# A change to a kernel

A Trainium2 kernel in raw Bass. Each change is traced through the code before it is run; then its result is given, and at the end why.

## The inputs

From the reference program:

~~~python
D_MODEL = 1024
BATCH = 1
SEQ = 256
DEPTH = 1
DEC_BATCH = 1
DEC_SEQ = 1024
PAST_LEN = 256
GRID_W = 64
EPS = 1e-6
D_HY = 512
HY_SHORT = 3
N_BANDS = 8
FILT_EMB = 1 + 2 * N_BANDS
FILT_HID = 64
DECAY_SLOW = -math.log(1e-2) / 1.5
DECAY_FAST = -math.log(1e-2) / 0.3
D_FN = 512
N_FN_GROUPS = 4
FN_GROUP = D_FN // N_FN_GROUPS
D_RG = 1024
N_RG_BLOCKS = 8
RG_BLOCK = D_RG // N_RG_BLOCKS
RG_CONV = 4
RG_C = 8.0
D_FF = -(-8 * D_MODEL // (3 * 256)) * 256
D_IN = 3 * D_HY + D_FN + 2 * D_RG + 3 * D_MODEL
SPLITS = (3 * D_HY, 3 * D_HY + D_FN, 3 * D_HY + D_FN + D_RG, 3 * D_HY + D_FN + 2 * D_RG)
kernel_name = 'hybrid_hyena_fnet_rglru_prefix_step'
_drawn_inputs = setup_inputs
def setup_inputs(seed: int = 0) -> dict:
    key = jax.random.key(seed)
    ks = iter(jax.random.split(key, 48))
    def nrm(shape, scale):
        return jax.random.normal(next(ks), shape, jnp.float32) * scale
    D = D_MODEL
    lam_u = jax.random.uniform(next(ks), (DEPTH, 2, D_RG), jnp.float32, 0.9, 0.999)
    return {
        'x_prompt': nrm((BATCH, SEQ, D), 1.0),
        'x_sample': nrm((DEC_BATCH, DEC_SEQ, D), 1.0),
        'c': nrm((DEC_BATCH, D), 1.0),
        'state_rglru': nrm((DEC_BATCH, DEPTH, 2, D_RG), 0.5),
        'c_ctx': nrm((D,), 1.0),
        'norm1_g': 1.0 + nrm((DEPTH, D), 0.02),
        'norm2_g': 1.0 + nrm((DEPTH, D), 0.02),
        'w_ada': nrm((DEPTH, D, 6 * D), 0.5 * D ** -0.5),
        'b_ada': nrm((DEPTH, 6 * D), 0.01),
        'w_in': nrm((DEPTH, D, D_IN), D ** -0.5),
        'hy_conv_w': nrm((DEPTH, HY_SHORT, 3 * D_HY), HY_SHORT ** -0.5),
        'hy_conv_b': nrm((DEPTH, 3 * D_HY), 0.01),
        'hy_f_w1': nrm((DEPTH, FILT_EMB, FILT_HID), FILT_EMB ** -0.5),
        'hy_f_b1': nrm((DEPTH, FILT_HID), 0.1),
        'hy_f_w2': nrm((DEPTH, FILT_HID, FILT_HID), FILT_HID ** -0.5),
        'hy_f_b2': nrm((DEPTH, FILT_HID), 0.1),
        'hy_f_w3': nrm((DEPTH, FILT_HID, 4 * D_HY), FILT_HID ** -0.5),
        'hy_f_freq': 1.0 + nrm((DEPTH, FILT_HID), 0.1),
        'hy_bias': nrm((DEPTH, 2, D_HY), 0.1),
        'w_a': nrm((DEPTH, D_HY, D), D_HY ** -0.5),
        'w_b': nrm((DEPTH, D_FN, D), D_FN ** -0.5),
        'rg_conv_w': nrm((DEPTH, RG_CONV, D_RG), RG_CONV ** -0.5),
        'rg_conv_b': nrm((DEPTH, D_RG), 0.01),
        'rg_wr': nrm((DEPTH, 2, N_RG_BLOCKS, RG_BLOCK, RG_BLOCK), RG_BLOCK ** -0.5),
        'rg_br': nrm((DEPTH, 2, D_RG), 0.01),
        'rg_wi': nrm((DEPTH, 2, N_RG_BLOCKS, RG_BLOCK, RG_BLOCK), RG_BLOCK ** -0.5),
        'rg_bi': nrm((DEPTH, 2, D_RG), 0.01),
        'rg_lam': jnp.log(lam_u) - jnp.log1p(-lam_u),
        'w_c': nrm((DEPTH, D_RG, D), D_RG ** -0.5),
        'w_o': nrm((DEPTH, D, D), D ** -0.5),
        'w_gu': nrm((DEPTH, D, 2 * D_FF), D ** -0.5),
        'w_down': nrm((DEPTH, D_FF, D), D_FF ** -0.5),
        'final_g': 1.0 + nrm((D,), 0.02),
    }
def setup_inputs(seed=0):
    import zlib
    import numpy as np
    out = dict(_drawn_inputs(seed))
    spreads = {}
    factors = {'state_rglru': 8.0,
     'norm1_g': 3.687,
     'norm2_g': 8.0,
     'rg_br': 29.325,
     'rg_bi': 26.166,
     'final_g': 7.554,
     'rg_conv_b': 6.258}
    for name, (base, spread) in spreads.items():
        noise = np.random.default_rng([zlib.crc32(name.encode()), seed]).standard_normal(out[name].shape)
        drawn = base * np.exp(spread * noise) if base else spread * noise
        out[name] = __import__('jax').numpy.asarray(drawn.astype(out[name].dtype))
    for name, factor in factors.items():
        out[name] = (out[name] * factor).astype(out[name].dtype)
    return out
~~~

## The kernel

This version passes the check below. Parts that the changes do not touch are left out, as marked.

~~~python
import math
from contextlib import ExitStack
import numpy as np
import concourse.bass as bass
from concourse import mybir
F32 = mybir.dt.float32
F32R = mybir.dt.float32r
ALU = mybir.AluOpType
ACT = mybir.ActivationFunctionType
AX_X = mybir.AxisListType.X
P = 128
D = 1024
KD = D // P
LAT, CTX = 1024, 256
T = LAT + CTX
NL, NC = LAT // P, CTX // P
NT = NL + NC
PIECES = [(0, 512, 0), (512, 1024, 0), (1024, 1280, 1)]
# ... lines 19 to 24 left out
RG_C = 8.0
FILT_EMB, FILT_HID = 17, 64
FH = 9 + 3
# ... lines 28 to 35 stand in the diff
V_HY = V_BADA + 48
V_LAM = V_HY + 64
# ... lines 38 to 40 left out
R_CONV, R_CONVB, R_BR, R_BI, R_ST = 512, 516, 517, 519, 521
R_ALL = 523
TILES_L1, TILES_L2, TILES_L3 = 16, 16, 24
TILES_A, TILES_C, TILES_O = 4, 8, 8
# ... lines 45 to 151 left out
        self.eng, self.sem, self.n = eng, sem, 0
# ... lines 153 to 161 left out
    def add(self, ins):
        ins.then_inc(self.sem, 1)
        self.n += 1
    def settle(self):
        if self.n:
            self.eng.wait_ge(self.sem, self.n)
# ... lines 168 to 175 left out
    def add(self, out, a, b):
        self.chain.loose(self.dve.tensor_tensor(out, a, b, ALU.add))
# ... lines 178 to 185 left out
class MixUnits:
    def __init__(self, base, units):
        self.base, self.units = list(base), units
    def uses(self, b):
        return len([j for j in range(self.units) if j % MIX_BANKS == b])
    def bank(self, j):
        return j % MIX_BANKS
    def nth(self, it, j):
        b = j % MIX_BANKS
        return it * self.uses(b) + (self.base[b] + j // MIX_BANKS)
    def after(self, passes):
        return [self.base[b] + passes * self.uses(b) for b in range(MIX_BANKS)]
# ... lines 198 to 227 left out
def build_program(nc, dr):
    ctx = ExitStack()
    with ctx:
        def sem(name):
            return ctx.enter_context(nc.semaphore(name))
        def sb(stack, name, shape, dt=F32):
            return stack.enter_context(nc.sbuf_tensor(name, shape, dt))
# ... lines 235 to 240 stand in the diff
        mod = sb(ctx, "mod", [P, 48, 2])
        norm_a = sb(ctx, "norm_a", [P, KD, 2])
        fin = sb(ctx, "fin", [P, KD, 2])
        ones = sb(ctx, "ones", [P, P])
        eps = sb(ctx, "eps", [P, 1])
# ... lines 246 to 249 left out
        sp_w = sb(ctx, "sp_w", [P, 6, 2 * KD])
# ... lines 251 to 254 left out
        banks = ctx.enter_context(nc.psum_tensor("ps", [P, 8 * 512], F32))
        ps = [banks[:, 512 * b:512 * b + 512] for b in range(8)]
        fwd_stack = ExitStack()
        fwd = sb(fwd_stack, "fwd", [P, FH, 3, P])
        filt_ada = sb(fwd_stack, "filt_ada", [P, T])
        h2f = filt_ada[:, :]
# ... lines 261 to 280 stand in the diff
        decay = sb(st, "decay", [P, NT, P])
        w3 = sb(st, "w3", [P, 2 * P])
        taps = sb(st, "taps", [P, NT, 2, P])
        tsum = sb(st, "tsum", [P, NT, P])
# ... lines 285 to 288 left out
        taps_sq_b = kstage[:, 0:2 * NT, :]
        st.close()
        st = ExitStack()
# ... lines 292 to 301 left out
        st = ExitStack()
# ... lines 303 to 310 left out
        st = ExitStack()
# ... lines 312 to 322 left out
        st.close()
        low_stack = ExitStack()
# ... lines 325 to 327 left out
        st = ExitStack()
        side = [sb(st, f"side{s}", [P, T]) for s in range(2)]
# ... lines 330 to 337 stand in the diff
        act_hi = sb(st, "act_hi", [P, 2, T], F32R)
        act_lo = sb(st, "act_lo", [P, 2, T], F32R)
        st.close()
        low_stack.close()
        st = ExitStack()
        wf_hi = list(w_hi) + [sb(st, f"wf_hi{s}", [P, D], F32R) for s in range(2, 6)]
        wf_lo = list(w_lo) + [sb(st, f"wf_lo{s}", [P, D], F32R) for s in range(2, 6)]
        sil = [sb(st, f"sil{s}", [P, 512]) for s in range(2)]
        a32 = [sb(st, f"a32_{s}", [P, 512]) for s in range(2)]
        st.close()
# ... lines 348 to 356 stand in the diff
        fn_const_in, fn_in, hy_const_in = sem("fn_const_in"), sem("fn_in"), sem("hy_const_in")
        v_in, xg_in, k_in = sem("v_in"), sem("xg_in"), sem("k_in")
# ... lines 359 to 365 left out
        proj_done = [sem(f"proj_done{b}") for b in range(3)]
        proj_free = [sem(f"proj_free{b}") for b in range(3)]
        mix_done = [sem(f"mix_done{b}") for b in range(MIX_BANKS)]
        mix_free = [sem(f"mix_free{b}") for b in range(MIX_BANKS)]
        act_step, dve_step = sem("act_step"), sem("dve_step")
        pool_step = sem("pool_step")
        consts_set = sem("consts_set")
        csilu_set = sem("csilu_set")
        arg_ready = sem("arg_ready")
        sin_ready = sem("sin_ready")
        ada_row_ready = sem("ada_row_ready")
        mod_ready = sem("mod_ready")
        sp_ready = sem("sp_ready")
# ... lines 379 to 384 stand in the diff
        taps_ready, taps_sq = sem("taps_ready"), sem("taps_sq")
        ss_ready = sem("ss_ready")
# ... lines 387 to 402 left out
        f_free = [sem(f"f_free{b}") for b in range(8)]
        ahi_ready, act_ready = sem("ahi_ready"), sem("act_ready")
# ... lines 405 to 414 stand in the diff
        u2 = MixUnits(u1_last.after(1), 12 + 5 + 3 + 12)
        RG_UNIT, FN1_UNIT, FN2_UNIT = (0, 12 + 5 + 3), 12, 12 + 5
        u3 = MixUnits(u2.after(KD // 2), 2 * (3 + 6 + 5))
        out_base = u3.after(CH)
        NORM_BANKS = (1, 2, 3)
        def mix(b):
            return ps[FIRST_MIX + b]
# ... lines 422 to 431 left out
        def _(sp):
            def load_tile(t, slot):
                sp.dma_start(w_raw[slot][:], stream[t]).then_inc(raw_in[slot], 16)
# ... lines 435 to 467 stand in the diff
                sp.dma_start(decay[:], dr["decay"][i]).then_inc(decay_in, 16)
            def l1_pass(i, last):
# ... lines 470 to 472 left out
                    load_taps(i + 1)
                sp.wait_ge(hy_conved, 2 * i + 2)
# ... lines 475 to 481 stand in the diff
                sp.dma_start(dr["hy_s"][2 * i + 1], hout[1][:]).then_inc(hy_stored[1], 16)
                sp.wait_ge(k_ready, i + 1)
                sp.dma_start(dr["k_s"][i], kstage[:]).then_inc(k_stored, 16)
            load_taps(0)
# ... lines 486 to 492 stand in the diff
            sp.dma_start(fn_t[:], dr["fn_t"]).then_inc(fn_const_in, 16)
            def l2_pair(m, last):
                sp.wait_ge(zb_stored, 16 * m + 16)
                sp.dma_start(fn_u[:], dr["hy_s"][m + 12]).then_inc(fn_in, 16)
                for s in range(2):
# ... lines 498 to 503 left out
                    if s == 1:
                        sp.wait_ge(mix_free[u2.bank(FN2_UNIT + 2)], u2.nth(m, FN2_UNIT + 2) + 1)
                        sp.dma_start(dr["zb_s"][m], fn_y).then_inc(zb_stored, 16)
                    if last and s:
                        sp.wait_ge(zb_stored, 16 * (1 + CH))
                        sp.dma_start(ident3[:], dr["ident"]).then_inc(hy_const_in, 16)
                        sp.dma_start(fwd3[:], dr["fwd"]).then_inc(hy_const_in, 16)
# ... lines 511 to 521 left out
            def load_z(n, src):
                buf, loaded, _, splits = raw_z(n)
# ... lines 524 to 526 left out
            def l3_pass(c, last):
                t = 6 * c + L3_TILE0
                for order in range(2):
# ... lines 530 to 535 left out
                    for g in range(3):
# ... lines 537 to 539 left out
                        for b in range(3):
                            sp.wait_ge(proj_free[b], t + (j + 2))
# ... lines 542 to 591 left out
        def _(pool):
# ... lines 593 to 617 left out
            for q in range(FFN_TILES):
                if q < 2:
                    pool.wait_ge(proj_done[2], OUT_TILE0 + 1 + 31 + q)
# ... lines 621 to 628 left out
        def _(pe):
# ... lines 630 to 634 left out
            def projection(use, ws, xs, cols, made=None, pieces=(0, 1, 2)):
                for b in pieces:
                    a, e, _ = PIECES[b]
                    pe.wait_ge(proj_free[b], use)
                    for k, (w, x) in enumerate(zip(ws, xs)):
                        if made:
                            pe.wait_ge(made, len(xs) * b + k + 1)
                        ins = split_product(ps[b][:, 0:e - a], [w[0][:, cols[k]], w[1][:, cols[k]]],
                                            [x[0][:, a:e], x[1][:, a:e]], k == 0, k == len(ws) - 1)
                    ins.then_inc(proj_done[b], 1)
# ... lines 645 to 649 left out
            def mix_unit(units, it, j):
                b = units.bank(j)
                pe.wait_ge(mix_free[b], units.nth(it, j))
                return mix(b), mix_done[b]
            def ada_row_unit(units, it, j, slots, loads):
                out, done = mix_unit(units, it, j)
                for n, slot in enumerate(slots):
                    pe.wait_ge(ada_in[slot], loads)
                    for k in range(KD):
                        g = k % QUADS
                        ins = mm(out[QUAD * g:QUAD * g + QUAD, n * 256:(n + 1) * 256], csilu[:, k, :],
                                 ada_w[slot][:, k * 256:(k + 1) * 256], start=k < QUADS, stop=k >= KD - QUADS)
                ins.then_inc(done, 1)
            def ada_turn_unit(units, it, j, rows, at, width):
                out, done = mix_unit(units, it, j)
                pe.wait_ge(ada_row_ready, rows)
                for q in range(width // P):
# ... lines 667 to 698 stand in the diff
                for s in range(4):
                    q = 4 * block_j + s
                    o = out[:, s * P:(s + 1) * P]
                    re, im = a_buf[:, q, :], a_buf[:, IMAG_AT[q], :] if HAS_IMAG[q] else None
                    terms = [(0, re), (1, im)] if not imag else [(2, re), (0, im)]
                    terms = [x for x in terms if x[1] is not None]
# ... lines 705 to 711 stand in the diff
                    banks_of = [mix_unit(units, it, j0 + j) for j in group]
                    for s in range(2):
                        for half, j in enumerate(group):
                            out, done = banks_of[half]
                            tile = 2 * j + s
                            rows = slice(half * FILT_HID, (half + 1) * FILT_HID)
                            ins = mm(out[:, s * 256:(s + 1) * 256], h2f[rows, tile * P:(tile + 1) * P], w3[rows, :],
                                     start=True, stop=True)
# ... lines 720 to 726 stand in the diff
                projection_tile(2 * i + 1, 1)
                out, done = mix_unit(units, it, 4)
                pe.wait_ge(ss_ready, i + 1)
                for seq in range(2):
                    ins = mm(out[:, 2 * seq:2 * seq + 2], ss_k[:, seq, :], ones[:, 0:2], start=True, stop=True)
                ins.then_inc(done, 1)
# ... lines 733 to 739 stand in the diff
            projection_tile(0, 0, h_ready)
            taps_units(u_taps, 0, 0, 16)
# ... lines 742 to 744 left out
            def fnet_channels(c):
                pe.wait_ge(fn_const_in, 32)
                pe.wait_ge(fna_ready, c + 1)
                for j in range(5):
                    out, done = mix_unit(u2, c, FN1_UNIT + j)
                    for s in range(2):
# ... lines 751 to 759 left out
                        for n, (place, m) in enumerate(terms):
                            ins = mm(o, fn_a[:, place, :], fn_ch[:, m:m + 2, :], start=n == 0,
                                     stop=n == len(terms) - 1)
                    ins.then_inc(done, 1)
            def fnet_tokens(c):
                for j in range(5):
                    pe.wait_ge(mix_free[u2.bank(FN1_UNIT + j)], u2.nth(c, FN1_UNIT + j) + 1)
                for j in range(3):
                    out, done = mix_unit(u2, c, FN2_UNIT + j)
                    for f in range(4 * j, min(4 * j + 4, NT)):
                        for part in range(2):
                            ins = mm(out[:, (f % 4) * P:(f % 4 + 1) * P], fn_c[:, f, part, :],
                                     fn_t[:, f, part, :], start=part == 0, stop=part == 1)
                    ins.then_inc(done, 1)
            with pe.Fori(0, KD // 2) as m:
                for s in range(2):
# ... lines 776 to 782 left out
                    for j in range(12):
                        out, done = mix_unit(u2, m, RG_UNIT[s] + j)
                        a, e, _ = PIECES[j % 3]
                        mm(out[:, 0:e - a], rpack[s][:, (j // 3) * P:(j // 3 + 1) * P], xr[:, a:e],
                           start=True, stop=True).then_inc(done, 1)
# ... lines 788 to 851 left out
            for p, (a, e, _) in enumerate(PIECES):
# ... lines 853 to 855 left out
                mm(mix(b)[:, 0:e - a], ones[:], sq_sum[:, a:e], start=True, stop=True).then_inc(mix_done[b], 1)
            for b in range(3):
                pe.wait_ge(proj_free[b], use0 + 32)
            for b in (0, 4):
                pe.wait_ge(mix_free[b], out_base[b])
            with pe.Fori(0, FFN_STEPS) as s:
                for p, (a, e, _) in enumerate(PIECES):
                    for j in range(2):
                        for up in range(2):
# ... lines 865 to 869 left out
                            for k in range(KD):
                                if j == 0 and up == 0:
                                    pe.wait_ge(h2_ready, KD * p + k + 1)
                                ins = split_product(ps[n % 4][:, 0:e - a],
                                                    [wf_hi[q][:, k * P:(k + 1) * P], wf_lo[q][:, k * P:(k + 1) * P]],
                                                    [h_hi[:, k, a:e], h_lo[:, k, a:e]], k == 0, k == KD - 1)
                            ins.then_inc(f_done[n % 4], 1)
                pe.wait_ge(split_done, FFN_TILES * s + (MIX_TILES + FFN_TILES))
                for p, (a, e, _) in enumerate(PIECES):
                    pe.wait_ge(act_ready, 6 * s + (2 * p + 2))
                    for m in range(KD):
# ... lines 881 to 883 left out
                        for j in range(2):
                            ins = split_product(ps[b][:, 0:e - a],
                                                [w[4 + j][:, m * P:(m + 1) * P] for w in (wf_hi, wf_lo)],
                                                [act_hi[:, j, a:e], act_lo[:, j, a:e]], j == 0, j == 1)
                        ins.then_inc(f_done[b], 1)
            for p, (a, e, _) in enumerate(PIECES):
                pe.wait_ge(f_free[p], 1 + 3 * FFN_STEPS)
                pe.wait_ge(sq3_summed, (KD - 1) * (p + 1))
                mm(ps[p][:, 0:e - a], ones[:], sq_end_sum[p], start=True, stop=True).then_inc(ms3_ready, 1)
        @block.scalar
        def _(act):
            own = Chain(act, act_step)
            fn = nc.scalar.activation
            def take_mix(units, it, j):
                b = units.bank(j)
                act.wait_ge(mix_done[b], units.nth(it, j) + 1)
                return mix(b), mix_free[b]
            def mix_taken(units, it, j):
                act.wait_ge(mix_free[units.bank(j)], units.nth(it, j) + 1)
            def take_proj(use, b):
                act.wait_ge(proj_done[b], use + 1)
# ... lines 905 to 951 stand in the diff
                act.wait_ge(proj_done[0], tile + 2)
                act.wait_ge(proj_done[1], tile + 2)
                fn(hout[s][:, 0:LAT], banks[:, 0:LAT], ACT.Identity, bias=vec[:, bass.ds(4 * tile + (V_HY + 3), 1)],
                   scale=vec[:, bass.ds(4 * tile + (V_HY + 1), 1)]).then_inc(hy_base, 1)
                act.wait_ge(vec_in, 16)
                act.wait_ge(proj_done[2], tile + 2)
                fn(hout[s][:, LAT:T], ps[2][:, 0:CTX], ACT.Identity, bias=vec[:, bass.ds(4 * tile + (V_HY + 3), 1)],
                   scale=vec[:, bass.ds(4 * tile + (V_HY + 1), 1)]).then_inc(hy_base, 1)
            def into_padded(use, dst):
                for b, (a, e, seq) in enumerate(PIECES):
                    src, free = take_proj(use, b)
                    at = PAD_CTX if seq else PAD_LAT + a
                    fn(dst[:, at:at + e - a], src[:, 0:e - a], ACT.Copy).then_inc(free, 1)
            def taps_squares(i):
                act.wait_ge(taps_ready, i + 1)
                act.wait_ge(k_stored, 16 * i + 16)
                fn(taps_sq_b, taps[:, :, :, :].rearrange("p n d c -> p (n d) c"), ACT.Square).then_inc(taps_sq, 1)
            def take_k(units, it, unit, j, imag):
                src, free = take_mix(units, it, unit)
                base = FH * imag + 4 * j
                fn(kstage[:, base:base + 4, :].rearrange("p a c -> p (a c)"), src, ACT.Copy).then_inc(free, 1)
# ... lines 973 to 979 stand in the diff
                act.wait_ge(ss_ready, i + 1)
                for j in range(3):
                    take_k(units, it, 1 + j, j, 0)
                conv_base(2 * i + 1, 1)
                src, free = take_mix(units, it, 4)
                fn(k_root[:, bass.ds(i, 1), :], src[:, 0:4].unsqueeze(1), ACT.Sqrt, bias=eps[:, 0:1]).then_inc(free, 1)
                for j in range(3):
                    take_k(units, it, 5 + j, j, 1)
                for j in (1, 2, 3, 5, 6, 7):
                    mix_taken(units, it, j)
                act.sem_inc(k_ready, 1)
# ... lines 991 to 999 left out
            def take_fnet_channels(c):
                for j in range(5):
                    src, free = take_mix(u2, c, FN1_UNIT + j)
                    fn(fn_c[:, 2 * j:2 * j + 2, :, :].rearrange("p a b c -> p (a b c)"), src[:, 0:512],
                       ACT.Copy).then_inc(free, 1)
            def take_fnet_tokens(c):
                for j in range(3):
                    src, free = take_mix(u2, c, FN2_UNIT + j)
# ... lines 1008 to 1015 left out
                    fn(dst, src, ACT.Copy).then_inc(free, 1)
            with act.Fori(0, KD // 2) as m:
                for s in range(2):
# ... lines 1019 to 1024 left out
                    for b, (a, e, _) in enumerate(PIECES):
                        src, free = take_proj(2 * n + (L2_TILE0 + 2), b)
                        fn(g_ry[:, a:e], src[:, 0:e - a], ACT.Gelu_apprx_tanh).then_inc(free, 1)
# ... lines 1028 to 1110 left out
            def ffn_step(s, first):
                for n in range(7):
                    if first and n == 2:
                        round_normed(2, norm2_u, 3 * KD, u2_ready, h2_hi)
                    if n < 6:
# ... lines 1116 to 1121 left out
                        fn(sil[n % 2][:, 0:e - a], ps[b][:, 0:e - a], ACT.Silu).then_inc(f_free[b], 1)
                    if n >= 1:
# ... lines 1124 to 1130 left out
                        fn(act_hi[:, q % 2, a:e], a32[q % 2][:, 0:e - a], ACT.Copy).then_inc(ahi_ready, 1)
# ... lines 1132 to 1135 left out
            for p, (a, e, _) in enumerate(PIECES):
                for k in range(KD):
# ... lines 1138 to 1144 left out
                    fn(dst, x1[:, k, a:e], ACT.Square).then_inc(sq3_ready, 1)
            for p, (a, e, _) in enumerate(PIECES):
                act.wait_ge(ms3_ready, p + 1)
                fn(ps[p][:, 0:e - a], ps[p][:, 0:e - a], ACT.Sqrt, bias=eps[:, 0:1],
                   scale=1.0 / D).then_inc(root3_ready, 1)
        @block.vector
        def _(dve):
            own = Chain(dve, dve_step)
            bf = Butterfly(dve, own)
            tt, ts, stt = nc.vector.tensor_tensor, nc.vector.tensor_scalar, nc.vector.scalar_tensor_tensor
            def take_mix(units, it, j):
                b = units.bank(j)
                dve.wait_ge(mix_done[b], units.nth(it, j) + 1)
                return mix(b), mix_free[b]
            def mix_taken(units, it, j):
                dve.wait_ge(mix_free[units.bank(j)], units.nth(it, j) + 1)
            def proj_taken(use):
# ... lines 1162 to 1183 stand in the diff
                   vec[:, bass.ds(2 * group + V_BADA, n)].unsqueeze(2).to_broadcast([P, n, 2]),
                   ALU.add).then_inc(free, 1)
                dve.wait_ge(free, units.nth(it, j) + 1)
                dve.sem_inc(mod_ready, 1)
            def softplus():
                dve.wait_ge(vec_in, 16)
                lam = vec[:, V_LAM:V_LAM + 16]
                w = [sp_w[:, n, :] for n in range(6)]
                own(ts(w[0], lam, -1.0, None, ALU.mult))
                own(tt(w[1], lam, w[0], ALU.min))
                own(ts(w[0], w[0], 0.0, None, ALU.max))
                dve.sem_inc(sp_ready, 1)
                dve.wait_ge(sp_e, 1)
                own(ts(w[3], w[2], 1.0, None, ALU.add))
                dve.sem_inc(sp_ready, 1)
                own(ts(w[5], w[3], 1.0, None, ALU.subtract))
                own(ts(sp_pos[:], w[5], 0.0, None, ALU.is_equal))
                own(tt(w[5], w[5], sp_pos[:], ALU.add))
                own(nc.vector.reciprocal(w[5], w[5]))
                dve.wait_ge(sp_l, 1)
                own(tt(w[4], w[4], sp_pos[:], ALU.add))
                own(tt(w[4], w[4], w[5], ALU.mult))
                own(tt(w[4], w[4], w[2], ALU.mult))
# ... lines 1207 to 1226 stand in the diff
                            vec[:, gain:gain + KD], ALU.add, ALU.mult))
            def norm_piece(p, x, root, u_at, shift_chunk, made, rounded, ready):
                a, e, seq = PIECES[p]
                for k in range(KD + 1):
                    if k < KD:
                        if KD * p + k >= 2:
                            dve.wait_ge(ready, KD * p + k - 1)
                        stt(u_at(k, a, e), x[:, k, a:e], norm_a[:, k, seq:seq + 1], root, ALU.mult,
                            ALU.mult).then_inc(made, 1)
                    if k:
                        dve.wait_ge(rounded, KD * p + k)
# ... lines 1238 to 1246 stand in the diff
                left = vec[:, bass.ds(4 * tile + V_HY, 1)]
                right = vec[:, bass.ds(4 * tile + (V_HY + 2), 1)]
                dve.wait_ge(hy_base, 2 * tile + 2)
                own.add(stt(h[:, 1:LAT], banks[:, 0:LAT - 1], left, h[:, 1:LAT], ALU.mult, ALU.add))
                own.add(stt(h[:, LAT + 1:T], ps[2][:, 0:CTX - 1], left, h[:, LAT + 1:T], ALU.mult, ALU.add))
                own.settle()
                own.add(stt(h[:, 0:LAT - 1], banks[:, 1:LAT], right, h[:, 0:LAT - 1], ALU.mult, ALU.add))
                own.add(stt(h[:, LAT:T - 1], ps[2][:, 1:CTX], right, h[:, LAT:T - 1], ALU.mult, ALU.add))
                own.settle()
                for b in range(3):
                    dve.sem_inc(proj_free[b], 1)
                dve.sem_inc(hy_conved, 1)
            def depthwise(out, src, taps_at, bias, count, left, last_sem):
                for a, e, seq in SEQS:
                    at = (PAD_CTX if seq else PAD_LAT) - left
# ... lines 1262 to 1269 left out
                dve.sem_inc(last_sem, 1)
# ... lines 1271 to 1276 left out
            def make_taps(units, it, j0, loads):
                dve.wait_ge(decay_in, loads)
                for j in range(5):
                    src, free = take_mix(units, it, j0 + j)
# ... lines 1281 to 1286 left out
                    ins.then_inc(free, 1)
# ... lines 1288 to 1291 left out
                dve.sem_inc(taps_ready, 1)
# ... lines 1293 to 1538 left out
    fwd = np.zeros((P, FH, 3, P))
# ... lines 1540 to 1559 left out
    feats, windows = [], []
# ... lines 1561 to 1568 left out
    return np.concatenate(feats, axis=1).astype(f32), np.concatenate([decay, decay], axis=0)
# ... lines 1570 to 1580 left out
    fwd, inv, fn_ch, fn_t = dft_constants()
    feats, decay = filter_constants()
# ... lines 1583 to 1601 left out
    vec = np.concatenate([columns(np.asarray(norm1_g)[0]), columns(np.asarray(norm2_g)[0]),
                          columns(np.asarray(final_g)), columns(np.asarray(b_ada)[0]), hy, lam,
                          np.asarray(hy_bias)[0].reshape(8, P).T, sel], axis=1)
# ... lines 1605 to 1620 left out
        "f_w2": np.tile(np.asarray(hy_f_w2)[0], (1, 2)),
        "f_vec": np.tile(np.stack([np.asarray(hy_f_b1)[0], np.asarray(hy_f_b2)[0], np.asarray(hy_f_freq)[0]], axis=1),
                         (2, 1)),
# ... lines 1624 to 1634 left out
    dr = {k: nc.dram_tensor(f"in_{k}", v.shape, F32, kind="ExternalInput").ap() for k, v in arrays.items()}
    for name, shape in (("y", (P, KD, T)), ("state_out", (P, KD, 2))):
        dr[name] = nc.dram_tensor(f"out_{name}", shape, F32, kind="ExternalOutput").ap()
    for name, shape in SCRATCH:
        dr[name] = nc.dram_tensor(f"scratch_{name}", shape, F32).ap()
# ... lines 1640 to 1644 left out
~~~

## The check

Each version is built for the chip and then run in the instruction-level simulator with its race detector on. The run must end, and the outputs must be finite and agree with the reference within bounds. A version can fail by a data race, a semaphore race, a deadlock, NaN or inf, wrong values, a read of memory that it has not written, or a refusal by the build. The simulator fills memory that was never written with NaN and refuses most reads of bytes that still belong to an earlier tile.

## Change 1, to the kernel above

~~~diff
--- before.py
+++ after.py
@@ -28,8 +28,8 @@
 PAD_LAT, PAD_CTX, PAD_T = 2, 2 + LAT + 2, 2 + LAT + 2 + CTX + 2
 HALF_GROUPS = 24
 ADA_FIRST = 8
+ROWS_FIRST = ADA_FIRST // 2
 QUAD, QUADS = 32, 4
-SQUARES_AT = ((0,), (1, 2), (3, 4), (5,), (6,), (7,), (), ())
 FIRST_MIX = 3
 MIX_BANKS = 5
 V_N1, V_N2, V_FG, V_BADA = 0, KD, 2 * KD, 3 * KD
@@ -235,6 +235,12 @@
         w_raw = [sb(ctx, f"w_raw{s}", [P, D]) for s in range(2)]
         w_hi = [sb(ctx, f"w_hi{s}", [P, D], F32R) for s in range(2)]
         w_lo = [sb(ctx, f"w_lo{s}", [P, D], F32R) for s in range(2)]
+        st = ExitStack()
+        ada_early = [sb(st, f"ada_early{s}", [P, KD * 256]) for s in range(2, ADA_FIRST)]
+        feats = sb(st, "feats", [FILT_EMB, T])
+        h1f = sb(st, "h1f", [FILT_HID, T])
+        arg, turns = sb(st, "arg", [P, T]), sb(st, "turns", [P, T])
+        st.close()
         h_hi = sb(ctx, "h_hi", [P, KD, T], F32R)
         h_lo = sb(ctx, "h_lo", [P, KD, T], F32R)
         vec = sb(ctx, "vec", [P, V_ALL])
@@ -261,20 +267,16 @@
         ada_row = sb(fwd_stack, "ada_row", [P, 512])
         ada_w = [sb(fwd_stack, f"ada_w{s}", [P, KD * 256]) for s in range(2)]
         ident = sb(fwd_stack, "ident", [P, P])
-        fwd_flat = fwd[:, :, :, :].rearrange("p q m f -> p (q m f)")
-        ada_w += [fwd_flat[:, s * KD * 256:(s + 1) * KD * 256] for s in range(2)]
+        ada_w += ada_early
         st = ExitStack()
         x_in = sb(st, "x_in", [P, KD, T])
-        x_sq_sum = sb(st, "x_sq_sum", [P, T])
-        x_sq = sb(st, "x_sq", [P, T])
-        rstd0 = sb(st, "rstd0", [P, T])
+        x_sq = [sb(st, f"x_sq{s}", [P, T]) for s in range(2)]
+        u_t = [sb(st, f"u_t{s}", [P, 512]) for s in range(2)]
+        rstd_col = sb(st, "rstd_col", [P, 2 * NT])
+        rstd_diag = sb(st, "rstd_diag", [P, NT, P])
         f_vec = sb(st, "f_vec", [P, 3])
         f_w1 = sb(st, "f_w1", [FILT_EMB, FILT_HID])
         f_w2 = sb(st, "f_w2", [FILT_HID, P])
-        feats = x_sq_sum[0:FILT_EMB, :]
-        h1f = x_in[0:FILT_HID, 7, :]
-        arg = x_in[:, 6, :]
-        turns = x_in[:, 5, :]
         st.close()
         st = ExitStack()
         hout = [sb(st, f"hout{s}", [P, T]) for s in range(2)]
@@ -330,8 +332,6 @@
         zraw = [sb(st, f"zraw{s}", [P, T]) for s in range(2)]
         st.close()
         sq_o, sq_sum = zraw
-        def norm1_u(k, a, e):
-            return x_in[:, k, a:e]
         def norm2_u(k, a, e):
             return side[k % 2][:, a:e]
         st = ExitStack()
@@ -348,9 +348,10 @@
         sq_end = sil
         sq_end_sum = [w_raw[0][:, 0:512], w_raw[0][:, 512:1024], w_raw[1][:, 0:256]]
         vec_in, consts_in, cvec_in = sem("vec_in"), sem("consts_in"), sem("cvec_in")
+        ident_in = sem("ident_in")
         filt1_in, filt_in = sem("filt1_in"), sem("filt_in")
         x_loaded = [sem(f"x_loaded{k}") for k in range(KD)]
-        ada_in = [sem(f"ada_in{s}") for s in range(4)]
+        ada_in = [sem(f"ada_in{s}") for s in range(ADA_FIRST)]
         raw_in = [sem(f"raw_in{s}") for s in range(2)]
         decay_in, w3_in = sem("decay_in"), sem("w3_in")
         rpack_in = [sem(f"rpack_in{s}") for s in range(2)]
@@ -379,6 +380,7 @@
         sp_e, sp_l = sem("sp_e"), sem("sp_l")
         sq_ready = sem("sq_ready")
         x_sq_summed = sem("x_sq_summed")
+        rms_ready, diag_ready, norm_ready = sem("rms_ready"), sem("diag_ready"), sem("norm_ready")
         u_ready, hi_ready, h_ready = sem("u_ready"), sem("hi_ready"), sem("h_ready")
         rin_zero = sem("rin_zero")
         hy_base, hy_conved = sem("hy_base"), sem("hy_conved")
@@ -405,10 +407,11 @@
         sq3_ready, sq3_summed = sem("sq3_ready"), sem("sq3_summed")
         ms3_ready, root3_ready = sem("ms3_ready"), sem("root3_ready")
         y_out = sem("y_out")
-        FILT_UNIT = (0, 1, 2, 4, 5, 7)
-        ROW_UNIT = (3, 6) + tuple(range(9, 20, 2))
-        TURN_UNIT = tuple(range(8, 21, 2)) + (21,)
-        u_setup = MixUnits([0] * MIX_BANKS, 6 + 2 * ADA_FIRST)
+        FILT_UNIT = (0, 1, 2, 4, 5, 6)
+        SQUARES_UNIT = 3
+        ROW_UNIT = tuple(range(7, 7 + 2 * ROWS_FIRST, 2))
+        TURN_UNIT = tuple(range(8, 8 + 2 * ROWS_FIRST, 2))
+        u_setup = MixUnits([0] * MIX_BANKS, 6 + 1 + 2 * ROWS_FIRST)
         u_taps = MixUnits(u_setup.after(1), 5)
         u1 = MixUnits(u_taps.after(1), 1 + 1 + 3 + 5 + 3 + 1)
         u1_last = MixUnits(u1.after(7), 1 + 1 + 3 + 3 + 1)
@@ -435,33 +438,26 @@
             def load_ahead(t, slot):
                 sp.wait_ge(split_done, t + 1)
                 load_tile(t + 2, slot)
-            sp.dma_start(feats, dr["feats"]).then_inc(filt1_in, 16)
+            sp.dma_start(feats[:], dr["feats"]).then_inc(filt1_in, 16)
             sp.dma_start(f_w1[:], dr["f_w1"]).then_inc(filt1_in, 16)
             sp.dma_start(f_vec[:], dr["f_vec"]).then_inc(filt_in, 16)
             sp.dma_start(f_w2[:], dr["f_w2"]).then_inc(filt_in, 16)
+            sp.dma_start(x_in[:, 0, :], dr["x"][0]).then_inc(x_loaded[0], 16)
             sp.dma_start(cvec[:], dr["cvec"]).then_inc(cvec_in, 16)
-            sp.dma_start(ident[:], dr["ident"]).then_inc(consts_in, 16)
+            for k in range(1, KD):
+                sp.dma_start(x_in[:, k, :], dr["x"][k]).then_inc(x_loaded[k], 16)
             sp.dma_start(vec[:], dr["vec"]).then_inc(vec_in, 16)
-            def load_x(chunks):
-                for k in chunks:
-                    sp.dma_start(x_in[:, k, :], dr["x"][k]).then_inc(x_loaded[k], 16)
-            for g in range(4):
+            sp.dma_start(ident[:], dr["ident"]).then_inc(ident_in, 16)
+            for g in range(ADA_FIRST):
                 sp.dma_start(ada_w[g][:], dr["w_ada"][g]).then_inc(ada_in[g], 16)
-                load_x(((0,), (1,), (2,), (3, 4))[g])
-            for g in range(4, ADA_FIRST + 2):
-                sp.wait_ge(ada_row_ready, g - 3)
-                sp.dma_start(ada_w[g % 4][:], dr["w_ada"][g]).then_inc(ada_in[g % 4], 16)
-                if g == 4:
-                    sp.wait_ge(sin_ready, 6)
-                    load_x((5,))
-                if g == 5:
-                    load_x((6, 7))
+            load_tile(0, 0)
+            load_tile(1, 1)
+            sp.dma_start(fwd[:], dr["fwd"]).then_inc(consts_in, 16)
+            sp.wait_ge(ada_row_ready, 1)
+            for g in range(2):
+                sp.dma_start(ada_w[g][:], dr["w_ada"][ADA_FIRST + g]).then_inc(ada_in[g], 16)
             for stored in (k_stored, za_stored, zb_stored, zc_stored, gate_stored, hy_stored[0], hy_stored[1]):
                 sp.sem_inc(stored, 16)
-            sp.wait_ge(ada_row_ready, ADA_FIRST)
-            sp.dma_start(fwd[:], dr["fwd"]).then_inc(consts_in, 16)
-            load_tile(0, 0)
-            load_tile(1, 1)
             sp.wait_ge(h_ready, 3 * KD)
             def load_taps(i):
                 sp.dma_start(w3[:], dr["w3"][i]).then_inc(w3_in, 16)
@@ -475,7 +471,7 @@
                 sp.dma_start(dr["hy_s"][2 * i], hout[0][:]).then_inc(hy_stored[0], 16)
                 load_ahead(2 * i + 1, 1)
                 if not last:
-                    sp.wait_ge(ada_row_ready, i + (ADA_FIRST + 1))
+                    sp.wait_ge(ada_row_ready, i + (ROWS_FIRST + 1))
                     for g in range(2):
                         sp.dma_start(ada_w[g][:], dr["w_ada"][2 * i + (ADA_FIRST + 2 + g)]).then_inc(ada_in[g], 16)
                 sp.wait_ge(hy_conved, 2 * i + 3)
@@ -486,7 +482,7 @@
             with sp.Fori(0, 7) as i:
                 l1_pass(i, False)
             l1_pass(7, True)
-            sp.wait_ge(mod_ready, ADA_FIRST + 8)
+            sp.wait_ge(mod_ready, ROWS_FIRST + 8)
             sp.wait_ge(k_stored, 16 * 9)
             sp.dma_start(rpack[0][:], dr["rpack"][0]).then_inc(rpack_in[0], 16)
             sp.dma_start(fn_ch[:], dr["fn_ch"]).then_inc(fn_const_in, 16)
@@ -667,32 +663,37 @@
                     ins = mm(out[:, 2 * q:2 * q + 2], ada_row[:, at + q * P:at + (q + 1) * P],
                              vec[:, V_SEL:V_SEL + 2], start=True, stop=True)
                 ins.then_inc(done, 1)
-            def first_rows(g):
-                ada_row_unit(u_setup, 0, ROW_UNIT[g], [g % 4], 16 * (g // 4 + 1))
             pe.wait_ge(filt1_in, 32)
             for j, (a, e, _) in enumerate(PIECES):
                 out, done = mix_unit(u_setup, 0, FILT_UNIT[j])
                 mm(out[0:FILT_HID, 0:e - a], f_w1[:, :], feats[:, a:e], start=True, stop=True).then_inc(done, 1)
+            pe.wait_ge(consts_set, 3)
+            out, done = mix_unit(u_setup, 0, SQUARES_UNIT)
+            for k in range(KD):
+                pe.wait_ge(sq_ready, k + 1)
+                for tile in range(NT):
+                    ins = mm(out[:, 2 * tile:2 * tile + 2], x_sq[k % 2][:, tile * P:(tile + 1) * P], ones[:, 0:2],
+                             start=k == 0 and tile == 0, stop=k == KD - 1, skip_group_check=True)
+                ins.then_inc(x_sq_summed, 1)
+                if k == KD - 1:
+                    pe.wait_ge(x_sq_summed, KD)
+                    pe.sem_inc(done, 1)
+                if k == KD - 2:
+                    pe.wait_ge(filt_in, 32)
+                    pe.wait_ge(sin_ready, 1)
+                    for j, (a, e, _) in enumerate(PIECES):
+                        o, o_done = mix_unit(u_setup, 0, FILT_UNIT[3 + j])
+                        mm(o[:, 0:e - a], f_w2[:, :], h1f[:, a:e], start=True, stop=True).then_inc(o_done, 1)
             pe.wait_ge(csilu_set, 2)
             pe.wait_ge(vec_in, 16)
-            first_rows(0)
-            pe.wait_ge(filt_in, 32)
-            for j, (a, e, _) in enumerate(PIECES):
-                out, done = mix_unit(u_setup, 0, FILT_UNIT[3 + j])
-                pe.wait_ge(sin_ready, j + 1)
-                mm(out[:, 0:e - a], f_w2[:, :], h1f[:, a:e], start=True, stop=True).then_inc(done, 1)
-                if j == 1:
-                    first_rows(1)
-            pe.wait_ge(consts_in, 16)
-            pe.wait_ge(consts_set, 3)
-            for g in range(ADA_FIRST):
-                if 2 <= g + 1 < ADA_FIRST:
-                    first_rows(g + 1)
-                ada_turn_unit(u_setup, 0, TURN_UNIT[g], g + 1, g % 2 * 256, 256)
-                if g == ADA_FIRST - 3:
-                    pe.wait_ge(x_sq_summed, KD - 1)
+            for r in range(ROWS_FIRST):
+                ada_row_unit(u_setup, 0, ROW_UNIT[r], [2 * r, 2 * r + 1], 16)
+                ada_turn_unit(u_setup, 0, TURN_UNIT[r], r + 1, 0, 512)
+                if r == 0:
+                    pe.wait_ge(diag_ready, 1)
                     for b, (a, e, _) in enumerate(PIECES):
-                        mm(ps[b][:, 0:e - a], ones[:], x_sq_sum[:, a:e],
+                        mm(ps[b][:, 0:e - a], ones[:],
+                           rstd_diag[:, a // P:e // P, :].rearrange("p t m -> p (t m)"),
                            start=True, stop=True).then_inc(proj_done[b], 1)
             def fwd_unit(units, it, j, block_j, imag, a_buf, mats):
                 out, done = mix_unit(units, it, j)
@@ -705,7 +706,7 @@
                     for n, (m, part) in enumerate(terms):
                         ins = mm(o, mats[:, q, m, :], part, start=n == 0, stop=n == len(terms) - 1)
                 ins.then_inc(done, 1)
-            pe.wait_ge(consts_in, 32)
+            pe.wait_ge(consts_in, 16)
             def taps_units(units, it, j0, loads):
                 pe.wait_ge(w3_in, loads)
                 for group in ((0, 1), (2, 3), (4,)):
@@ -720,7 +721,7 @@
                             if s == 1:
                                 ins.then_inc(done, 1)
             def l1_pass(i, units, it, last):
-                ada_row_unit(units, it, 0, range(2), 16 * i + 16 * (ADA_FIRST // 4 + 1))
+                ada_row_unit(units, it, 0, range(2), 16 * i + 32)
                 pe.wait_ge(fa_ready, 2 * i + 1)
                 for j in range(3):
                     fwd_unit(units, it, 1 + j, j, False, f_a, fwd)
@@ -733,7 +734,7 @@
                 pe.wait_ge(fa_ready, 2 * i + 2)
                 for j in range(3):
                     fwd_unit(units, it, 5 + j, j, True, f_a, fwd)
-                ada_turn_unit(units, it, 8, i + (ADA_FIRST + 1), 0, 512)
+                ada_turn_unit(units, it, 8, i + (ROWS_FIRST + 1), 0, 512)
                 if not last:
                     taps_units(units, it, 9, 16 * i + 32)
                     projection_tile(2 * i + 2, 0)
@@ -905,47 +906,43 @@
                 return ps[b], proj_free[b]
             act.wait_ge(cvec_in, 16)
             fn(csilu[:, :, 0:2], cvec[:], ACT.Silu).then_inc(csilu_set, 1)
-            def take_row(g):
-                src, free = take_mix(u_setup, 0, ROW_UNIT[g])
-                if g > 1:
-                    act.wait_ge(mod_ready, g - 1)
-                own(fn(ada_row[:, g % 2 * 256:g % 2 * 256 + 256], src[:, 0:256], ACT.Copy))
+            for k in range(KD):
+                act.wait_ge(x_loaded[k], 16)
+                if k >= 2:
+                    act.wait_ge(x_sq_summed, k - 1)
+                fn(x_sq[k % 2][:], x_in[:, k, :], ACT.Square).then_inc(sq_ready, 1)
+                if k == KD - 3:
+                    act.wait_ge(arg_ready, 1)
+                    fn(h1f[:, :], arg[0:FILT_HID, :], ACT.Sin).then_inc(sin_ready, 1)
+            act.wait_ge(consts_set, 3)
+            src, free = take_mix(u_setup, 0, SQUARES_UNIT)
+            own(fn(rstd_col[:, :], src[:, 0:2 * NT], ACT.Sqrt, bias=eps[:, 0:1], scale=1.0 / D))
+            act.sem_inc(free, 1)
+            act.sem_inc(rms_ready, 1)
+            for r in range(ROWS_FIRST):
+                src, free = take_mix(u_setup, 0, ROW_UNIT[r])
+                act.wait_ge(mod_ready, r)
+                own(fn(ada_row[:, :], src[:, :], ACT.Copy))
                 act.sem_inc(free, 1)
                 act.sem_inc(ada_row_ready, 1)
-            for j in range(6):
-                a, e, _ = PIECES[j % 3]
-                act.wait_ge(arg_ready, j + 1)
-                rows = FILT_HID if j < 3 else P
-                fn((h1f if j < 3 else h2f)[:, a:e], arg[0:rows, a:e], ACT.Sin).then_inc(sin_ready, 1)
-                if j in (1, 3):
-                    take_row(j // 2)
-            for g in range(ADA_FIRST):
-                for k in SQUARES_AT[g]:
-                    act.wait_ge(x_loaded[k], 16)
-                    if k >= 2:
-                        act.wait_ge(x_sq_summed, k - 1)
-                    fn((x_sq if k else x_sq_sum)[:], x_in[:, k, :], ACT.Square).then_inc(sq_ready, 1)
-                if g == 3:
-                    act.wait_ge(sp_ready, 1)
-                    fn(sp_w[:, 2, :], sp_w[:, 1, :], ACT.Exp).then_inc(sp_e, 1)
-                    act.wait_ge(sp_ready, 2)
-                    fn(sp_w[:, 4, :], sp_w[:, 3, :], ACT.Ln).then_inc(sp_l, 1)
-                if g == ADA_FIRST - 2:
-                    act.wait_ge(consts_set, 3)
-                    for b, (a, e, _) in enumerate(PIECES):
-                        src, free = take_proj(0, b)
-                        fn(rstd0[:, a:e], src[:, 0:e - a], ACT.Sqrt, bias=eps[:, 0:1],
-                           scale=1.0 / D).then_inc(free, 1)
-                if 2 <= g + 1 < ADA_FIRST:
-                    take_row(g + 1)
+                if r == 0:
+                    act.wait_ge(arg_ready, 2)
+                    fn(h2f[:, :], arg[:, :], ACT.Sin).then_inc(sin_ready, 1)
             def round_normed(p, u_at, shift_chunk, made, rounded):
                 a, e, seq = PIECES[p]
                 for k in range(KD):
                     act.wait_ge(made, KD * p + k + 1)
                     fn(h_hi[:, k, a:e], u_at(k, a, e), ACT.Identity,
                        bias=mod[:, shift_chunk + k, seq:seq + 1]).then_inc(rounded, 1)
-            for p in range(3):
-                round_normed(p, norm1_u, 0, u_ready, hi_ready)
+            act.wait_ge(norm_ready, 1)
+            for p, (a, e, seq) in enumerate(PIECES):
+                for k in range(KD):
+                    fn(h_hi[:, k, a:e], x_in[:, k, a:e], ACT.Identity, bias=mod[:, k, seq:seq + 1],
+                       scale=norm_a[:, k, seq:seq + 1]).then_inc(hi_ready, 1)
+            act.wait_ge(sp_ready, 1)
+            fn(sp_w[:, 2, :], sp_w[:, 1, :], ACT.Exp).then_inc(sp_e, 1)
+            act.wait_ge(sp_ready, 2)
+            fn(sp_w[:, 4, :], sp_w[:, 3, :], ACT.Ln).then_inc(sp_l, 1)
             own.restart()
             def conv_base(tile, s):
                 act.wait_ge(hy_stored[s], 8 * tile + (16 - 8 * s))
@@ -973,7 +970,7 @@
             def l1_pass(i, units, it, last):
                 conv_base(2 * i, 0)
                 src, free = take_mix(units, it, 0)
-                act.wait_ge(mod_ready, i + ADA_FIRST)
+                act.wait_ge(mod_ready, i + ROWS_FIRST)
                 own(fn(ada_row[:, :], src[:, :], ACT.Copy))
                 act.sem_inc(free, 1)
                 act.sem_inc(ada_row_ready, 1)
@@ -1162,22 +1159,28 @@
                 for b in range(3):
                     dve.wait_ge(proj_free[b], use + 1)
             dve.wait_ge(filt_in, 32)
-            for j in range(6):
-                a, e, _ = PIECES[j % 3]
-                src, free = take_mix(u_setup, 0, FILT_UNIT[j])
-                if j >= 3:
-                    dve.wait_ge(sin_ready, j - 2)
-                layer = j // 3
+            for layer in range(2):
                 rows = P if layer else FILT_HID
-                x, n = arg[0:rows, a:e], turns[0:rows, a:e]
-                ts(x, src[0:rows, 0:e - a], f_vec[0:rows, layer:layer + 1], f_vec[0:rows, 2:3], ALU.add,
-                   ALU.mult).then_inc(free, 1)
-                dve.wait_ge(free, u_setup.nth(0, FILT_UNIT[j]) + 1)
+                if layer:
+                    dve.wait_ge(sin_ready, 1)
+                for j, (a, e, _) in enumerate(PIECES):
+                    src, free = take_mix(u_setup, 0, FILT_UNIT[3 * layer + j])
+                    ts(arg[0:rows, a:e], src[0:rows, 0:e - a], f_vec[0:rows, layer:layer + 1], f_vec[0:rows, 2:3],
+                       ALU.add, ALU.mult).then_inc(free, 1)
+                for j in range(3):
+                    mix_taken(u_setup, 0, FILT_UNIT[3 * layer + j])
+                x, n = arg[0:rows, :], turns[0:rows, :]
                 own(ts(n, x, 1.0 / (2 * math.pi), ROUND, ALU.mult, ALU.add))
                 own(ts(n, n, ROUND, None, ALU.subtract))
                 for part in TWO_PI:
                     own(stt(x, n, -part, x, ALU.mult, ALU.add))
                 ts(x, x, PI_BELOW, -PI_BELOW, ALU.min, ALU.max).then_inc(arg_ready, 1)
+            dve.wait_ge(rms_ready, 1)
+            own(nc.vector.reciprocal(rstd_col[:, :], rstd_col[:, :]))
+            dve.wait_ge(ident_in, 16)
+            tt(rstd_diag[:, :, :], ident[:, :].unsqueeze(1).to_broadcast([P, NT, P]),
+               rstd_col[:, :].rearrange("p (t s) -> p t s", s=2)[:, :, 0:1].to_broadcast([P, NT, P]),
+               ALU.mult).then_inc(diag_ready, 1)
             def ada_add(units, it, j, group, n):
                 src, free = take_mix(units, it, j)
                 tt(mod[:, bass.ds(2 * group, n), :], src[:, 0:2 * n].rearrange("p (a b) -> p a b", a=n),
@@ -1207,20 +1210,19 @@
                 own(tt(w[4], w[4], w[0], ALU.add))
                 own(ts(sp_pos[:], w[4], RG_C, None, ALU.mult))
                 own(ts(sp_neg[:], w[4], -RG_C, None, ALU.mult))
-            for g in range(ADA_FIRST):
-                for k in SQUARES_AT[g]:
-                    if k:
-                        dve.wait_ge(sq_ready, k + 1)
-                        if k >= 2:
-                            dve.wait_ge(x_sq_summed, k - 1)
-                        tt(x_sq_sum[:], x_sq_sum[:], x_sq[:], ALU.add).then_inc(x_sq_summed, 1)
-                if g == 3:
-                    softplus()
-                if g == ADA_FIRST - 2:
-                    for p, (a, e, _) in enumerate(PIECES):
-                        dve.wait_ge(proj_free[p], 1)
-                        own(nc.vector.reciprocal(rstd0[:, a:e], rstd0[:, a:e]))
-                ada_add(u_setup, 0, TURN_UNIT[g], g, 2)
+            dve.wait_ge(vec_in, 16)
+            for r in range(ROWS_FIRST):
+                ada_add(u_setup, 0, TURN_UNIT[r], 2 * r, 4)
+                if r == 0:
+                    for b in range(3):
+                        dve.wait_ge(proj_done[b], 1)
+                for k in ((0, 1, 2), (3, 4, 5), (6, 7), ())[r]:
+                    dve.wait_ge(x_loaded[k], 16)
+                    own.add(tt(x_in[:, k, :], x_in[:, k, :], banks[:, 0:T], ALU.mult))
+                if r == 2:
+                    own.settle()
+                    for b in range(3):
+                        dve.sem_inc(proj_free[b], 1)
             def norm_scale(gain, scale_chunk):
                 for s in range(2):
                     own(stt(norm_a[:, :, s], mod[:, scale_chunk:scale_chunk + KD, s], 1.0,
@@ -1238,9 +1240,22 @@
                         stt(h_lo[:, k - 1, a:e], u_at(k - 1, a, e), mod[:, shift_chunk + k - 1, seq:seq + 1],
                             h_hi[:, k - 1, a:e].bitcast(F32), ALU.add, ALU.subtract).then_inc(ready, 1)
             norm_scale(V_N1, KD)
-            for p, (a, e, _) in enumerate(PIECES):
-                norm_piece(p, x_in, rstd0[:, a:e], norm1_u, 0, u_ready, hi_ready, h_ready)
+            dve.sem_inc(norm_ready, 1)
+            for p, (a, e, seq) in enumerate(PIECES):
+                for k in range(KD + 1):
+                    n = KD * p + k
+                    if k < KD:
+                        if n >= 2:
+                            dve.wait_ge(h_ready, n - 1)
+                        ts(u_t[n % 2][:, 0:e - a], x_in[:, k, a:e], norm_a[:, k, seq:seq + 1], mod[:, k, seq:seq + 1],
+                           ALU.mult, ALU.add).then_inc(u_ready, 1)
+                    if k:
+                        dve.wait_ge(u_ready, n)
+                        dve.wait_ge(hi_ready, n)
+                        tt(h_lo[:, k - 1, a:e], u_t[(n - 1) % 2][:, 0:e - a], h_hi[:, k - 1, a:e].bitcast(F32),
+                           ALU.subtract).then_inc(h_ready, 1)
             dve.wait_ge(h_ready, 3 * KD)
+            softplus()
             own.restart()
             def conv_sides(tile, s):
                 h = hout[s]
~~~

### Trace

1. Hunks in order.
- Constants: `ROWS_FIRST` = 4 added, `SQUARES_AT` removed.
- A stack of `ada_early` (6), `feats`, `h1f`, `arg`, `turns` opens and closes before `h_hi`/`h_lo`.
- `ada_w` takes 8 slots; `fwd_flat` is gone.
- The x stack gains `x_sq` pairs, `u_t`, `rstd_col`, `rstd_diag`; `norm1_u` is gone.
- New semaphores: `ident_in`, eight `ada_in`, `rms_ready`, `diag_ready`, `norm_ready`.
- Setup units become 15.
- SP load order changes. PE gets squares by matmul and a diagonal broadcast. ACT and DVE setup, norm and softplus are rewritten; pass counts use `ROWS_FIRST`.

2. Units. `FILT_UNIT` 0,1,2,4,5,6, squares 3, rows 7,9,11,13 and turns 8,10,12,14 cover 0..14 once, three per bank. Bank 3 has squares, turn 0, row 3; bank 2 has filter 2, row 0, turn 2. Each is taken once, with `nth` equal to j // 5. `u_setup.after(1)` is 3 per bank, so `u_taps` starts where the counts stand. The counts agree.

3. Can the squares lose partial sums? The only start is `start=k == 0 and tile == 0`. The Trainium skill's PSUM page says that a first matmul clears the whole bank's bits on the quadrants written, so tiles 1..9 at k=0 find clear bits and overwrite; k=1..7 add. No second start reaches bank 3 before `done`. Columns 0..19 are all written, matching `src[:, 0:2 * NT]`. The definition of `mm` is left out, so its handling of `skip_group_check` is not visible.

4. Squares handshake. ACT k=2 waits `x_sq_summed` 1, the read of `x_sq[0]`; k=7 waits 6. At k=5 ACT squares, then waits `arg_ready` 1, which needs filter units 0..2, issued by PE first. PE after k=6 waits `sin_ready` 1, and ACT gave that before Square 6. DVE layer 1 waits `sin_ready` 1, then units 4,5,6. The final `pe.sem_inc(done, 1)` follows a wait on `x_sq_summed` 8. No cycle.

5. `arg` is rewritten in layer 1 after `sin_ready` 1, so the Sin read is over. `mix_taken` on all three units precedes the chained ops. The second Sin waits `arg_ready` 2 and writes all of `h2f`.

6. Rows, r=0: PE reads slots 0,1 at `ada_in` 16; ACT copies 512 columns and raises `ada_row_ready` to 1; the turn gives 8 columns; `ada_add(..., 2 * r, 4)` writes `mod[:, 0:4]`. r=3 writes 12:16. ACT's r=1 waits `mod_ready` 1, after the turn read `ada_row`. SP refills slots 0,1 after `ada_row_ready` 1; pass 0 waits `16 * i + 32` = 32, pass 1 waits 48 and gets it. The pass-0 refill wait is 5, the final `mod_ready` 12. These close.

7. Broadcast. The matmul of `ones` with `rstd_diag` gives every partition each token's rstd. DVE waits `proj_done` 1 on three banks and multiplies `x_in` by `banks[:, 0:T]`, one PSUM input. ACT's squares of `x_in` ended before `rms_ready`. `own.settle()` at r=2 precedes the three `proj_free` increments, so first use 1 is legal. `ident` is covered by `ident_in` 16.

8. Norm. ACT starts `h_hi` after `norm_ready`, when all four turns are read. DVE n=2 waits `h_ready` 1, freeing `u_t[0]`; at k=8, p=0 it reads `u_t[1]`, written at n=7, with `u_ready` 8 and `hi_ready` 8. The last count is 24. PE's `h_ready` waits are 8b+k+1. Consistent.

9. Overlay. `ada_early` is 6 × 8192 = 49152 bytes, the four others 20480: 69632 under the 81920 of `h_hi`/`h_lo`. Row reads end before `norm_ready`. The last `arg` read, the second Sin, is not waited on by count, but it precedes the `hi_ready` activations on ACT, which the skill's PSUM page calls strict FIFO. `h2f` reaches PE by the same path through `h_ready`. Decay and the later tiles wait for `h_ready` 24.

10. `softplus` runs after the norm on DVE, its ACT half after all `h_hi` writes; `sp_ready` 1, `sp_e`, `sp_ready` 2, `sp_l` alternate. `consts_in` now reaches 16 only; the printed waiter asks for 16.

11. Space, since the x stack grew and the total is near the limit. `w_raw`, `w_hi`, `w_lo`: 24576. `h_hi`, `h_lo`: 81920. `vec`: 72 + 64 + 16 + 8 + 2 = 162 columns, 648. `mod` 384, `norm_a` and `fin` 128, `ones` 512, `eps` 4, `sp_w` 384. Sum 108556. The fwd stack: `fwd` 12·3·128·4 = 18432, `filt_ada` 5120, `ada_row` 2048, two `ada_w` 16384, `ident` 512: 42496, giving 151052.

12. The x stack now: `x_in` 40960, `x_sq` 10240, `u_t` 4096, `rstd_col` 80, `rstd_diag` 5120, `f_vec` 12, `f_w1` 256, `f_w2` 512 = 61276. Before: 40960 + 15360 + 780 = 57100. The total of printed tiles becomes 212328.

13. Lines 246-249 and 251-254 are left out, but `csilu`, `cvec`, `k_root`, `sp_pos`, `sp_neg` are declared in no printed line. `csilu[:, k, :]` feeds an output of `QUAD` rows, so it is 8·32·4 = 1024 bytes. `cvec` is 64, `k_root` 128, `sp_pos` and `sp_neg` 64 each. With them the total is about 213672. With `csilu` alone it is 213352.

14. The limit: the Trainium skill's SBUF page gives 224 KiB active less 16 KiB of descriptor scratch, about 208 KiB, or 212992 bytes. The old total, about 209496, fits; the new one is over by about 680. The new x-stack tiles are live together with `fwd` and both halves of h, and the stack order offers no hole, since `ada_early`'s place is taken by h. Whether this program's builder keeps the scratch reserved is in lines left out; its DMAs printed here all issue from SP.

15. Weighing. Every synchronisation and index traced closes; the riskiest new access is `h_lo` over `arg`, closed by `dve.wait_ge(hi_ready, n)`. The byte count is the one open fault, met at build before anything runs, if the usual reservation holds. The forecast is a refusal for space, with a pass the alternative if the scratch is given up.

Verdict before the run: the build refuses it (chance of passing: 46 in 100).

### Result

The version passed the check. It also gave the right result on a Trainium2 chip.

## Why change 1 passed

A near version failed with a semaphore race:

~~~text
SemaphoreRace: DVE (I-5745) waits for semaphore $101 consts_in >= 16, which can be met by SP (I-66) (incremented it to 16) and also by SP (I-77) (incremented it to 32): on hardware the wait may pass after either.
~~~

From that version to this one:

~~~diff
--- before.py
+++ after.py
@@ -349,4 +349,5 @@
         sq_end_sum = [w_raw[0][:, 0:512], w_raw[0][:, 512:1024], w_raw[1][:, 0:256]]
         vec_in, consts_in, cvec_in = sem("vec_in"), sem("consts_in"), sem("cvec_in")
+        ident_in = sem("ident_in")
         filt1_in, filt_in = sem("filt1_in"), sem("filt_in")
         x_loaded = [sem(f"x_loaded{k}") for k in range(KD)]
@@ -447,5 +448,5 @@
                 sp.dma_start(x_in[:, k, :], dr["x"][k]).then_inc(x_loaded[k], 16)
             sp.dma_start(vec[:], dr["vec"]).then_inc(vec_in, 16)
-            sp.dma_start(ident[:], dr["ident"]).then_inc(consts_in, 16)
+            sp.dma_start(ident[:], dr["ident"]).then_inc(ident_in, 16)
             for g in range(ADA_FIRST):
                 sp.dma_start(ada_w[g][:], dr["w_ada"][g]).then_inc(ada_in[g], 16)
@@ -706,5 +707,5 @@
                         ins = mm(o, mats[:, q, m, :], part, start=n == 0, stop=n == len(terms) - 1)
                 ins.then_inc(done, 1)
-            pe.wait_ge(consts_in, 32)
+            pe.wait_ge(consts_in, 16)
             def taps_units(units, it, j0, loads):
                 pe.wait_ge(w3_in, loads)
@@ -1177,5 +1178,5 @@
             dve.wait_ge(rms_ready, 1)
             own(nc.vector.reciprocal(rstd_col[:, :], rstd_col[:, :]))
-            dve.wait_ge(consts_in, 16)
+            dve.wait_ge(ident_in, 16)
             tt(rstd_diag[:, :, :], ident[:, :].unsqueeze(1).to_broadcast([P, NT, P]),
                rstd_col[:, :].rearrange("p (t s) -> p t s", s=2)[:, :, 0:1].to_broadcast([P, NT, P]),
~~~

The place most easily broken is the load order on SP. This version issues `ident`, then eight `ada_w` loads and two tiles, then `sp.dma_start(fwd[:], dr["fwd"])`, with no wait between them.

In the near version `ident` and `fwd` both raised `consts_in`. The message names SP I-66 (to 16) and I-77 (to 32), both able to meet DVE's `consts_in >= 16`; the ten loads between them fit that gap. The deciding rule comes from the message, and the DMA page supports it: a count of 16 can be made of parts of two loads in flight, so `rstd_diag` could be built from an incomplete `ident`. That outcome on a chip was not run.

Here `.then_inc(ident_in, 16)` gives `ident` its own count, met by `dve.wait_ge(ident_in, 16)`; `fwd` is the only printed load on `consts_in`, met by `pe.wait_ge(consts_in, 16)`.

The earlier kernel shared `consts_in` safely: SP issued `fwd` after `sp.wait_ge(ada_row_ready, ADA_FIRST)`, and rows 2 to 7 lay beyond PE's wait for 16.

The trace in hindsight. Step 14 went wrong: "The old total, about 209496, fits; the new one is over by about 680". It took about 208 KiB as the builder's exact limit without evidence that the limit applied here, although it noted that the reservation was in unseen lines. The build accepted the kernel, so the limit or the sum was wrong; no message says which. Step 15 and the verdict rest on that figure, so "the one open fault" was no fault. Recounted, the printed declarations, with `vec` at the inferred 162 columns, come to 212328 bytes, under 212992; only the inferred tiles of step 13, chiefly 1024 for `csilu`, pass it. The printed code could not prove a refusal.

Steps 7 and 10 reached the right lines but only noted that `ident` is covered and that `consts_in` ends at 16. Neither asked why two semaphores are needed, though the SP order printed shows no wait between the two loads.

The handshake steps 2 to 6 and 8 recount correctly.

To carry over. When a change removes the wait that kept two DMAs on one semaphore apart, check every wait below the full sum and whether each load now has its own semaphore. A space total that crosses an approximate limit only through inferred tiles is not a proven refusal.
